# A change to a kernel

A Trainium2 kernel in Tile for eight cores. Each change is traced through the code before it is run; then its result is given, and at the end why.

## The inputs

From the reference program:

~~~python
D_MODEL = 1024
BATCH = 1
SEQ = 512
DEPTH = 1
GLA_HEADS = 4
GLA_QK = D_MODEL // 2
GLA_V = D_MODEL
GLA_DK = GLA_QK // GLA_HEADS
GLA_DV = GLA_V // GLA_HEADS
GLA_LOWRANK = 16
GLA_LOGIT_NORM = 16.0
HGRN_EXPAND = 128
HGRN_HEADS = D_MODEL // HGRN_EXPAND
HGRN_K = D_MODEL
HGRN_V = D_MODEL
HGRN_DV = HGRN_V // HGRN_HEADS
D_FF = ((8 * D_MODEL // 3 + 255) // 256) * 256
CONV_W = 3
CHUNK = 64
EPS = 1e-6
IN_SIZES = (GLA_QK, GLA_QK, GLA_V, GLA_V, GLA_LOWRANK,
            HGRN_K, HGRN_K, HGRN_V, HGRN_V, D_MODEL, D_MODEL)
D_IN = sum(IN_SIZES)
kernel_name = "hybrid_gla_hgrn2_convffn_adaln"
_drawn_inputs = setup_float32
def setup_float32(seed: int = 0) -> dict:
    key = jax.random.key(0)
    ks = jax.random.split(key, 20)
    def nrm(k, shape, scale):
        return jax.random.normal(k, shape, jnp.float32) * scale
    return {
        "x": nrm(ks[0], (BATCH, SEQ, D_MODEL), 1.0),
        "c": nrm(ks[1], (BATCH, D_MODEL), 1.0),
        "w_ada": nrm(ks[2], (DEPTH, D_MODEL, 6 * D_MODEL), 0.5 * D_MODEL ** -0.5),
        "b_ada": nrm(ks[3], (DEPTH, 6 * D_MODEL), 0.02),
        "norm_mix_w": 1.0 + nrm(ks[4], (DEPTH, D_MODEL), 0.02),
        "w_in": nrm(ks[5], (DEPTH, D_MODEL, D_IN), D_MODEL ** -0.5),
        "w_gk2": nrm(ks[6], (DEPTH, GLA_LOWRANK, GLA_QK), GLA_LOWRANK ** -0.5),
        "b_gk2": nrm(ks[7], (DEPTH, GLA_QK), 0.1),
        "gla_norm_w": 1.0 + nrm(ks[8], (DEPTH, GLA_DV), 0.02),
        "hgrn_lb": nrm(ks[9], (DEPTH + 1, HGRN_K), 0.1),
        "hgrn_norm_w": 1.0 + nrm(ks[10], (DEPTH, HGRN_DV), 0.02),
        "w_out": nrm(ks[11], (DEPTH, D_MODEL, D_MODEL), D_MODEL ** -0.5),
        "norm_ffn_w": 1.0 + nrm(ks[12], (DEPTH, D_MODEL), 0.02),
        "w_up": nrm(ks[13], (DEPTH, D_MODEL, 2 * D_FF), D_MODEL ** -0.5),
        "conv_w": nrm(ks[14], (DEPTH, CONV_W, 2 * D_FF), CONV_W ** -0.5),
        "conv_b": nrm(ks[15], (DEPTH, 2 * D_FF), 0.02),
        "w_down": nrm(ks[16], (DEPTH, D_FF, D_MODEL), D_FF ** -0.5),
        "final_norm_w": 1.0 + nrm(ks[17], (D_MODEL,), 0.02),
    }
def setup_float32(seed=0):
    import zlib
    import numpy as np
    out = dict(_drawn_inputs(seed))
    spreads = {}
    factors = {'b_ada': 2.736,
     'norm_mix_w': 8.0,
     'w_gk2': 2.728,
     'b_gk2': 8.0,
     'gla_norm_w': 27.145,
     'hgrn_lb': 8.0,
     'hgrn_norm_w': 22.985,
     'norm_ffn_w': 22.748,
     'conv_b': 21.99,
     'final_norm_w': 8.503}
    for name, (base, spread) in spreads.items():
        noise = np.random.default_rng([zlib.crc32(name.encode()), seed]).standard_normal(out[name].shape)
        drawn = base * np.exp(spread * noise) if base else spread * noise
        out[name] = __import__('jax').numpy.asarray(drawn.astype(out[name].dtype))
    for name, factor in factors.items():
        out[name] = (out[name] * factor).astype(out[name].dtype)
    return out
def setup_inputs():
    return {k: jnp.asarray(v).astype(jnp.bfloat16) for k, v in setup_float32(0).items()}
~~~

## The kernel

This version passes the check below.

~~~python
import numpy as np
import ml_dtypes
from concourse import mybir
import concourse.bass as bass
from concourse.alu_op_type import AluOpType as OP
BF = mybir.dt.bfloat16
F32 = mybir.dt.float32
ACT = mybir.ActivationFunctionType
AX = mybir.AxisListType
R8 = ("core_a", "core_b", "hbm")
R4 = ("core_a", "core_b")
EPS = 1e-6
OFF = dict(gq=0, gk=512, gv=1024, gg=2048, glr=3072, hq=3088, hf=4112, hi=5136, hg=6160, ma=7184, mb=8208)
def input_shard_spec():
    return {
        "c": (None, R8),
        "w_ada": (None, R8, None),
        "w_gk2": (None, None, R4),
        "b_gk2": (None, R4),
        "gla_norm_w": (None, "hbm"),
        "hgrn_lb": (None, R8),
    }
def kernel(tc, ins, outs):
    nc = tc.nc
    v, s, g, te = nc.vector, nc.scalar, nc.gpsimd, nc.tensor
    out = outs[0]
    NH, TN = 2, 256
    PC = ((0, 0, 32), (1, 0, 16), (1, 16, 16))
    pid = nc.sync.partition_id()
    ident_np = np.eye(128, dtype=np.float32).astype(ml_dtypes.bfloat16)
    pp_ = np.arange(128)[:, None] % 64
    mask_np = np.tile((np.arange(64)[None, :] >= pp_).astype(np.int16), (1, 4))
    sel_np = (np.arange(8)[:, None] // 2 == np.arange(8)[None, :] // 2).astype(np.float32) / 2
    ident_d = nc.inline_tensor(ident_np, name="c_ident")
    mask_d = nc.inline_tensor(mask_np, name="c_mask")
    sel_d = nc.inline_tensor(sel_np, name="c_sel")
    JM = ((0, 128), (1, 128), (2, 96))
    with tc.sbuf_pool(name="sb", bufs=1) as sb, tc.sbuf_pool(name="wk", bufs=1) as wk, \
            tc.psum_pool(name="ps", bufs=1) as ps, tc.manual_schedule(engines={
                mybir.EngineType.Activation, mybir.EngineType.SP, mybir.EngineType.DVE, mybir.EngineType.Pool, mybir.EngineType.PE}):
        def pj(name, shape=(128, 512), dt=F32):
            return ps.tile(list(shape), dt, name=name, tag="pj", bufs=3)
        def la(name, shape=(128, 512), dt=F32):
            return ps.tile(list(shape), dt, name=name, tag="la", bufs=2)
        def tl(name, shape, dt=F32, **kw):
            return sb.tile(list(shape), dt, name=name, **kw)
        def wt(name, shape, dt=F32, **kw):
            return wk.tile(list(shape), dt, name=name, **kw)
        c_sb = tl("c_sb", (128, 1), BF)
        c_act = tl("c_act", (128, 1), BF)
        wada = tl("wada", (128, 6144), BF, tag="wd")
        x_sb = tl("x_sb", (128, 4, 1024), BF, tag="xw")
        xo = tl("xo", (64, 1024), BF)
        xoT = tl("xoT", (128, 8, 64))
        hT = tl("hT", (128, 8, 512), BF)
        rowsA = tl("rowsA", (56, 128), BF)
        rowsB = tl("rowsB", (19, 128), BF)
        gt0 = tl("gt0", (1, 8))
        gt1 = tl("gt1", (1, 8))
        vec = tl("vec", (128, 80))
        cvr = tl("cvr", (8, 384), BF)
        cvv = tl("cvv", (128, 3, 8))
        ident = tl("ident", (128, 128), BF)
        mask = tl("mask", (128, 4, 64), mybir.dt.int16)
        rst = tl("rst", (128, 512))
        sel = tl("sel", (128, 8))
        wrow = tl("wrow", (128, 256), BF)
        one1024 = tl("one1024", (128, 128), BF)
        epsc = tl("epsc", (128, 1))
        wglr = tl("wglr", (128, 8, 32), BF)
        wgk0 = tl("wgk0", (16, 128), BF)
        wgs = tl("wgs", (128, 128), BF)
        whh = tl("whh", (128, 8, 2, 128), BF)
        wqk = tl("wqk", (128, 8, 2, 128), BF)
        wv = tl("wv", (128, 8, 2, 128), BF)
        wg = tl("wg", (128, 8, 4, 128), BF)
        wout = tl("wout", (128, 8, 1024), BF)
        wup = tl("wup", (128, 8, 2, 352), BF)
        adap = tl("adap", (128, 48))
        adag0 = tl("adag0", (128, 8, 16))
        adag1 = tl("adag1", (128, 8, 32))
        ada = tl("ada", (128, 48))
        ss = [tl(f"ss{h}", (128, 2)) for h in range(NH)]
        sx = [tl(f"sx{h}", (128, 2, 2)) for h in range(NH)]
        ssg = [tl(f"ssg{h}", (128, 8, 2)) for h in range(NH)]
        merged = [tl(f"merged{h}", (128, 8, 32), BF) for h in range(NH)]
        mg = [tl(f"mg{h}", (128, 8, 32), BF) for h in range(NH)]
        h2 = [[tl(f"h2{h}{i}", (128, 4, 32), BF) for i in range(2)] for h in range(NH)]
        H2 = [[tl(f"H2{h}{i}", (128, 8, 4, 32), BF) for i in range(2)] for h in range(NH)]
        hres = [tl(f"hres{h}", (128, 8, 32)) for h in range(NH)]
        hrs = [tl(f"hrs{h}", (128, 2, 8, 32), BF) for h in range(NH)]
        act = [[tl(f"act{p}{j}", (128, 8 * PC[p][2]), BF) for j in range(3)] for p in range(3)]
        pd = [[tl(f"pd{p}{q}", (128, 8, 4, PC[p][2]), BF) for q in range(2)] for p in range(3)]
        rv = [[tl(f"rv{p}{q}", (128, 8, 4, PC[p][2]), BF) for q in range(2)] for p in range(3)]
        fin = [tl(f"fin{h}", (128, 256), BF) for h in range(NH)]
        fin = [fin[0][:], fin[1][0:64], fin[1][64:128]]
        allt = [tl(f"allf{h}", (128, 8, 256), BF) for h in range(NH)]
        allf = [allt[0][:], allt[1][0:64], allt[1][64:128]]
        fmod = tl("fmod", (128, 8))
        gfb = tl("gfb", (128, 8), BF)
        identf = tl("identf", (128, 128))
        gfr = tl("gfr", (128, 1024), BF)
        shared = [adag0, adag1] + ssg + mg + H2[0] + H2[1] + rv[0] + rv[1] + rv[2] + allt
        with tc.collective(replica_groups=[list(range(8))], shared_outs=[t[:] for t in shared], sems=len(shared) + 4) as cc:
            semi = iter(cc.sems)
            def xchg(dst, src, **kw):
                sm = next(semi)
                n = cc.remote_dma_broadcast_einops(dst, src, remote_sem=sm, **kw)
                cc.wait_inc(sm, n, acquire=[dst])
            D = nc.sync.dma_start
            GD = nc.gpsimd.dma_start
            gate_i = [0]
            def gate(dep):
                i = gate_i[0]
                gate_i[0] += 1
                D(out=gt1[0:1, i:i + 1], in_=dep)
            D(out=c_sb[:], in_=ins["c"].rearrange("o p -> p o"))
            D(out=wada[:, 0:2048], in_=ins["w_ada"][0, :, 0:2048])
            D(out=rowsA[0:48, :], in_=ins["b_ada"][0].rearrange("(k p) -> k p", p=128))
            D(out=rowsA[48:56, :], in_=ins["norm_mix_w"][0].rearrange("(k p) -> k p", p=128))
            xr = ins["x"][0].rearrange("(a p) d -> p a d", p=128)
            for a in range(4):
                D(out=x_sb[:, a, :], in_=xr[:, a, :])
            W = ins["w_in"][0].rearrange("(k p) c -> p k c", p=128)
            GD(out=ident[:], in_=ident_d[:])
            g.memset(wglr[:], 0.0)
            GD(out=wgk0[:], in_=ins["w_gk2"][0])
            zz = tl("zz", (128, 128), BF)
            epsr = tl("epsr", (1, 128))
            oner = tl("oner", (1, 32))
            nhalf = tl("nhalf", (128, 1))
            g.memset(nhalf[:], -0.5)
            v.memset(epsr[:], EPS)
            v.memset(oner[:], 1.0)
            v.memset(cvr[:], 0.0)
            v.memset(zz[:], 0.0)
            v.memset(one1024[:], 1.0 / 1024)
            g.tensor_copy(identf[:], ident[:])
            v.memset(epsc[:], EPS)
            v.memset(wgs[:], 0.0)
            def warm(dep, n):
                pw = ps.tile([128, 512], F32, name="pw", tag="u", bufs=1)
                for _ in range(n):
                    te.matmul(pw[:], zz[:, 0:128], dep, start=True, stop=True)
            s.activation(c_act[:], c_sb[:], ACT.Silu)
            s.preload_act_table_set("natural_log_exp_and_others")
            rs = tl("rs", (128, 2, 4))
            lnx = tl("lnx", (128, 4))
            rstd = tl("rstd", (128, 4))
            pa = la("pa", (128, 16))
            for i in range(16):
                te.matmul(pa[:, i:i + 1], wada[:, i * 128:i * 128 + 128], c_act[:], start=True, stop=True)
            v.tensor_copy(adap[:, 0:16], pa[:])
            sm0 = next(semi)
            n0 = cc.remote_dma_broadcast_einops(adag0[:], adap[:, 0:16], remote_sem=sm0, repeat="R p f -> S p R f")
            g.tensor_copy(gt0[0:1, 0:1], adap[0:1, 0:1])
            GD(out=wglr[:, :, 0:16], in_=W[:, :, OFF["glr"]:OFF["glr"] + 16])
            gate(gt0[0:1, 0:1])
            cc.wait_inc(sm0, n0, acquire=[adag0[:]])
            pv = la("pv", (128, 80), BF)
            te.transpose(pv[:, 0:56], rowsA[:], ident[0:56, 0:56])
            dg = tl("dg", (128, 4, 128), BF)
            amod = tl("amod", (128, 8))
            PT = ("o", "la", "pj", "o", "la", "o", "la", "pj")
            pts = {}
            def x_sq(a):
                junk = wt("junk", (128, 1024), BF, tag="bd", bufs=2)
                s.activation(junk[:, 0:512], x_sb[:, a, 0:512], ACT.Square, accum_out=rs[:, 0, a:a + 1])
                v.scalar_tensor_tensor(junk[:, 512:1024], x_sb[:, a, 512:1024], 1.0, x_sb[:, a, 512:1024], op0=OP.mult, op1=OP.mult,
                                       accum_out=rs[:, 1, a:a + 1])
                v.tensor_tensor(rs[:, 0, a:a + 1], rs[:, 0, a:a + 1], rs[:, 1, a:a + 1], op=OP.add)
                if a < 3:
                    warm(x_sb[:, a, 0:512], 2)
            def x_rstd(a, n=1):
                s.activation(lnx[:, a:a + n], rs[:, 0, a:a + n], ACT.Ln, bias=epsc[:], scale=1.0 / 1024)
                s.activation(rstd[:, a:a + n], lnx[:, a:a + n], ACT.Exp, scale=-0.5)
            def x_dg(a):
                v.tensor_scalar(dg[:, a, :], ident[:], rstd[:, a:a + 1], None, op0=OP.mult)
            def x_pt(k, a):
                if k not in pts:
                    pts[k] = ps.tile([128, 512], F32, name="pt", tag=PT[k], bufs=dict(o=2, la=2, pj=3)[PT[k]])
                te.matmul(pts[k][:, a * 128:a * 128 + 128], x_sb[:, a, k * 128:k * 128 + 128], dg[:, a, :], start=True, stop=True)
            def x_ev(k):
                if k % 2 == 0:
                    v.tensor_scalar(hT[:, k, :], pts[k][:], amod[:, k:k + 1], ada[:, k:k + 1], op0=OP.mult, op1=OP.add)
                else:
                    s.activation(hT[:, k, :], pts[k][:], ACT.Identity, bias=ada[:, k:k + 1], scale=amod[:, k:k + 1])
            x_sq(0)
            x_sq(1)
            v.tensor_copy(vec[:, 0:56], pv[:, 0:56])
            x_rstd(0)
            x_sq(2)
            x_dg(0)
            x_sq(3)
            x_rstd(1, 2)
            x_rstd(3)
            x_dg(1)
            x_dg(2)
            v.tensor_reduce(ada[:, 0:16], adag0[:].rearrange("p r f -> p f r"), axis=AX.X, op=OP.add)
            v.tensor_tensor(ada[:, 0:16], ada[:, 0:16], vec[:, 0:16], op=OP.add)
            x_dg(3)
            v.scalar_tensor_tensor(amod[:], ada[:, 8:16], 1.0, vec[:, 48:56], op0=OP.add, op1=OP.mult)
            g.memset(rst[:], 1.0)
            g.memset(rst[:].rearrange("p (n u) -> p n u", u=64)[:, :, 0], 0.0)
            KK = [wt(f"KK{h}", (128, 2, 4, 128), BF) for h in range(NH)]
            scm = [wt(f"scm{h}", (128, 4, 128), BF) for h in range(NH)]
            for h in range(NH):
                g.memset(KK[h][:, :, :, 32:64], 0.0)
                g.memset(scm[h][:], 0.0)
            phf = pj("phf")
            phq = pj("phq")
            def hk(k, w, dst):
                te.matmul(dst[:], whh[:, k, w, :], hT[:, k, :], start=k == 0, stop=k == 7)
            for a in range(4):
                for k in range(5):
                    x_pt(k, a)
            warm(x_sb[:, 3, 0:512], 1)
            head = (pid // 2) * 128
            own = pid * 128
            cof = pid * 352
            def wl(dst, n, off):
                D(out=dst, in_=W[:, :, bass.ds(OFF[n] + off, 128)])
            wl(whh[:, :, 1, :], "hf", own)
            wl(whh[:, :, 0, :], "hq", own)
            D(out=rowsB[0:1, :], in_=ins["b_gk2"][:, :])
            D(out=rowsB[1:3, :], in_=ins["hgrn_lb"][:, :])
            D(out=rowsB[3:11, :], in_=ins["norm_ffn_w"][0].rearrange("(k p) -> k p", p=128))
            D(out=rowsB[11:19, :], in_=ins["final_norm_w"].rearrange("(k p) -> k p", p=128))
            wl(wqk[:, :, 1, :], "gk", head)
            wl(wqk[:, :, 0, :], "gq", head)
            wl(wv[:, :, 0, :], "gv", own)
            wl(wv[:, :, 1, :], "hi", own)
            for i, n in enumerate(("gg", "hg", "ma", "mb")):
                wl(wg[:, :, i, :], n, own)
            D(out=mask[:].rearrange("p a c -> p (a c)"), in_=mask_d[:])
            D(out=sel[:], in_=sel_d[bass.ds(pid, 1), :].broadcast_to([128, 8]))
            D(out=wrow[:, 0:128], in_=ins["gla_norm_w"][:, :].broadcast_to([128, 128]))
            D(out=wrow[:, 128:256], in_=ins["hgrn_norm_w"][:, :].broadcast_to([128, 128]))
            for a in range(2):
                D(out=wada[:, 2048 + a * 2048:4096 + a * 2048], in_=ins["w_ada"][0, :, 2048 + a * 2048:4096 + a * 2048])
            wdn = tl("wdn", (128, 4, 1024), BF, tag="xw")
            D(out=cvr[0:6, 0:352], in_=ins["conv_w"][0].rearrange("s (g c) -> (s g) c", g=2)[:, bass.ds(cof, 352)])
            D(out=cvr[6:8, 0:352], in_=ins["conv_b"][0].rearrange("(g c) -> g c", g=2)[:, bass.ds(cof, 352)])
            D(out=xo[0:32, :], in_=ins["x"][0, bass.ds(pid * 32, 32), :])
            for a in range(2):
                D(out=xo[32 + a * 16:48 + a * 16, :], in_=ins["x"][0, bass.ds(pid * 16 + 256 + a * 128, 16), :])
            wor = ins["w_out"][0].rearrange("(k p) d -> p k d", p=128)
            for k in range(0, 8, 2):
                D(out=wout[:, k:k + 2, :], in_=wor[:, k:k + 2, :])
            wur = ins["w_up"][0].rearrange("(k p) (g c) -> p k g c", p=128, g=2)
            def load_wup(k0, k1):
                for k in range(k0, k1, 2):
                    for gi in range(2):
                        D(out=wup[:, k:k + 2, gi, :], in_=wur[:, k:k + 2, gi, bass.ds(cof, 352)])
            load_wup(0, 2)
            for k in range(5):
                x_ev(k)
            for k in range(8):
                hk(k, 1, phf)
                if k < 3:
                    for a in range(4):
                        x_pt(k + 5, a)
                    x_ev(k + 5)
            s.preload_act_table_set("silu_and_others")
            pvb = la("pvb", (128, 20), BF)
            te.transpose(pvb[:, 0:19], rowsB[:], ident[0:19, 0:19])
            pg = la("pg")
            for k in range(8):
                jj = k % 4
                te.matmul(pg[32 * jj:32 * jj + 32, :], wglr[:, k, :], hT[:, k, :], start=k < 4, stop=k >= 4, tile_position=(0, 32 * jj))
            for k in range(8):
                hk(k, 0, phq)
            v.tensor_copy(vec[:, 72:75], pvb[:, 0:3])
            v.tensor_copy(vec[:, 56:72], pvb[:, 3:19])
            lbt = tl("lbt", (128, 6))
            v.tensor_tensor(lbt[:, 0:1], vec[:, 73:74], vec[:, 74:75], op=OP.subtract)
            s.activation(lbt[:, 1:2], lbt[:, 0:1], ACT.Tanh, scale=0.5)
            v.tensor_scalar(lbt[:, 2:3], lbt[:, 1:2], -0.25, 0.25, op0=OP.mult, op1=OP.add)
            v.tensor_scalar(lbt[:, 3:4], lbt[:, 1:2], 0.25, 0.75, op0=OP.mult, op1=OP.add)
            v.tensor_scalar(lbt[:, 4:5], lbt[:, 1:2], 0.25, -0.25, op0=OP.mult, op1=OP.add)
            bgk = tl("bgk", (128, 1))
            v.tensor_scalar(bgk[:], vec[:, 72:73], 1.0 / 16, None, op0=OP.mult)
            for j in range(4):
                v.tensor_scalar(wgs[32 * j:32 * j + 16, :], wgk0[:], 1.0 / 16, None, op0=OP.mult)
            def proj(dst, w):
                for k in range(8):
                    te.matmul(dst, w[:, k, :], hT[:, k, :], start=k == 0, stop=k == 7)
            glr = wt("glr", (128, 512), BF)
            pk = la("pk")
            th = wt("th", (128, 512))
            qs = wt("qs", (128, 512), BF)
            ab = wt("ab", (128, 512))
            mn = wt("mn", (128, 512))
            key = wt("key", (128, 512), BF)
            s.activation(th[:], phf[:], ACT.Tanh, scale=0.5)
            s.activation(qs[:], phq[:], ACT.Silu)
            s.preload_act_table_set("natural_log_exp_and_others")
            LG = wt("LG", (128, 2, 512))
            b = wt("b", (128, 2, 512))
            s.activation(LG[:, 1, :], th[:], ACT.Ln, bias=lbt[:, 3:4], scale=lbt[:, 2:3])
            v.tensor_copy(glr[:], pg[:])
            te.matmul(pk[:], wgs[:], glr[:], start=True, stop=True)
            v.tensor_scalar(key[:], th[:], lbt[:, 4:5], lbt[:, 2:3], op0=OP.mult, op1=OP.add)
            v.tensor_scalar(mn[:], pk[:], bgk[:], 0.0, op0=OP.add, op1=OP.min)
            s.activation(ab[:], pk[:], ACT.Abs, bias=bgk[:])
            s.activation(ab[:], ab[:], ACT.Exp, scale=-16.0)
            s.activation(ab[:], ab[:], ACT.Ln, bias=1.0)
            v.tensor_tensor_scan(b[:, 1, :], rst[:], LG[:, 1, :], 0.0, op0=OP.mult, op1=OP.add)
            vv = wt("vv", (128, 4, 256), BF)
            pvs = []
            def vvcp(a2):
                s.activation(vv[:, a2 * 2:a2 * 2 + 2, :], pvs[a2][:], ACT.Copy)
            pgk = ps.tile([128, 512], F32, name="pgk", tag="o", bufs=2)
            proj(pgk[:], wqk[:, :, 1, :])
            pgq = ps.tile([128, 512], F32, name="pgq", tag="o", bufs=2)
            proj(pgq[:], wqk[:, :, 0, :])
            for a2 in range(2):
                pvv = pj("pvv", (128, 2, 256))
                for a in range(2):
                    t0 = (a2 * 2 + a) * 128
                    for k in range(8):
                        te.matmul(pvv[:, a, :], hT[:, k, t0:t0 + 128], wv[:, k].rearrange("p g c -> p (g c)"), start=k == 0, stop=k == 7)
                pvs.append(pvv)
            e1 = wt("e1", (128, 2, 512), BF)
            e2 = wt("e2", (128, 2, 512), BF)
            qq = [wt(f"qq{h}", (128, 2, TN), BF) for h in range(NH)]
            kkf = [wt(f"kkf{h}", (128, 2, TN), BF) for h in range(NH)]
            qe = [wt(f"qe{h}", (128, 2, TN), BF) for h in range(NH)]
            kd = [wt(f"kd{h}", (128, 2, TN), BF) for h in range(NH)]
            ex = wt("ex", (128, 2, 48))
            sc_ = 128.0 ** -0.5
            def decay(hd):
                bh = b[:, hd, :]
                b4 = bh.rearrange("p (n u) -> p n u", u=32)
                bc = bh.rearrange("p (n u) -> p n u", u=64)
                bd = wt("bd", (128, 16, 32), bufs=2)
                v.tensor_tensor(bd[:], b4, b4[:, :, 15:16].broadcast_to([128, 16, 32]), op=OP.subtract)
                sm = wt("sm", (128, 48), bufs=2)
                g.tensor_copy(sm[:, 0:16], b4[:, :, 15])
                g.tensor_tensor(sm[:, 16:32].rearrange("p (n u) -> p n u", u=2),
                                bc[:, :, 63:64].broadcast_to([128, 8, 2]), bc[:, :, 15:48:32], op=OP.subtract)
                g.tensor_tensor(sm[:, 32:40], bc[:, :, 47], bc[:, :, 15], op=OP.subtract)
                g.tensor_copy(sm[:, 40:48], bc[:, :, 63])
                bdf = bd[:].rearrange("p n u -> p (n u)")
                s.activation(e2[:, hd, :], bdf, ACT.Exp, scale=-1.0)
                s.activation(e1[:, hd, :], bdf, ACT.Exp)
                s.activation(ex[:, hd, :], sm[:], ACT.Exp)
            def scaled_a(hd, h):
                cs = slice(h * TN, h * TN + TN)
                kh, qh, K = kkf[h][:, hd, :], qq[h][:, hd, :], KK[h]
                v.tensor_tensor(kh, (key if hd else pgk)[:, cs], e2[:, hd, cs], op=OP.mult)
                kk4 = kh.rearrange("p (n u) -> p n u", u=64)
                g.tensor_copy(K[:, hd, :, 0:32], kk4[:, :, 0:32])
                g.tensor_copy(K[:, hd, :, 96:128], kk4[:, :, 32:64])
                v.scalar_tensor_tensor(qh, (qs if hd else pgq)[:, cs], sc_, e1[:, hd, cs], op0=OP.mult, op1=OP.mult)
            def scaled_b(hd, h):
                exh = ex[:, hd, :]
                kh, qh, K = kkf[h][:, hd, :], qq[h][:, hd, :], KK[h]
                kk4 = kh.rearrange("p (n u) -> p n u", u=64)
                v.tensor_tensor(K[:, hd, :, 64:96], kk4[:, :, 0:32], exh[:, 32 + 4 * h:36 + 4 * h].unsqueeze(2).broadcast_to([128, 4, 32]), op=OP.mult)
                v.tensor_tensor(kd[h][:, hd, :].rearrange("p (n u) -> p n u", u=32), kh.rearrange("p (n u) -> p n u", u=32),
                                exh[:, 16 + 8 * h:24 + 8 * h].unsqueeze(2).broadcast_to([128, 8, 32]), op=OP.mult)
                (g if h else v).tensor_tensor(qe[h][:, hd, :].rearrange("p (n u) -> p n u", u=32), qh.rearrange("p (n u) -> p n u", u=32),
                                exh[:, 8 * h:8 * h + 8].unsqueeze(2).broadcast_to([128, 8, 32]), op=OP.mult)
            def scaled(hd, h):
                scaled_a(hd, h)
                scaled_b(hd, h)
            decay(1)
            g.tensor_scalar(wrow[:], wrow[:], 0.5, None, op0=OP.mult)
            vvcp(0)
            v.scalar_tensor_tensor(LG[:, 0, :], ab[:], -1.0 / 16, mn[:], op0=OP.mult, op1=OP.add)
            v.tensor_tensor_scan(b[:, 0, :], rst[:], LG[:, 0, :], 0.0, op0=OP.mult, op1=OP.add)
            decay(0)
            vvcp(1)
            s.preload_act_table_set("silu_and_others")
            scaled(1, 0)
            scaled(0, 0)
            def ada2_send():
                pb = la("pb", (128, 32))
                for i in range(32):
                    te.matmul(pb[:, i:i + 1], wada[:, 2048 + i * 128:2048 + i * 128 + 128], c_act[:], start=True, stop=True)
                v.tensor_copy(adap[:, 16:48], pb[:])
                xchg(adag1[:], adap[:, 16:48], repeat="R p f -> S p R f")
            S = {}
            G = [wt(f"G{h}", (128, 2, 256), BF) for h in range(NH)]
            def attn_a(h):
                pkt = la("pkt", (128, 2, 2, 128), BF)
                kdT = wt("kdT", (128, 2, 2, 128), BF, bufs=2)
                for hd in (1, 0):
                    for a in range(2):
                        te.transpose(pkt[:, hd, a, :], kd[h][:, hd, a * 128:a * 128 + 128], ident[:])
                psc = la("psc", (128, 2, 2, 64))
                for hd in (1, 0):
                    for c in range(4):
                        q0 = 64 * (c % 2)
                        te.matmul(psc[q0:q0 + 64, hd, c // 2, 0:32], KK[h][:, hd, c, 0:64], qq[h][:, hd, c * 64:c * 64 + 32], start=True, stop=True)
                        te.matmul(psc[q0:q0 + 64, hd, c // 2, 32:64], KK[h][:, hd, c, 64:128], qq[h][:, hd, c * 64 + 32:c * 64 + 64], start=True, stop=True)
                s.activation(kdT[:], pkt[:], ACT.Copy)
                sch = scm[h]
                for q0 in (0, 64):
                    v.copy_predicated(sch[q0:q0 + 64, :, q0:q0 + 64], mask[q0:q0 + 64], psc[q0:q0 + 64].rearrange("p a b c -> p (a b) c"))
                return kdT
            def attn_b(h, kdT, fill):
                sch = scm[h]
                oT = ps.tile([128, 2, 2, 128], F32, name="oT", tag="o", bufs=2)
                oTs[h] = oT
                U = [ps.tile([128, 4, 128], F32, name="U", tag="u", bufs=1), la("U1", (128, 4, 128))]
                for c in range(4):
                    for hd in (1, 0):
                        q0, ga = 64 * (c % 2), h * 2 + c // 2
                        te.matmul(U[c % 2][:, hd * 2 + c // 2, :], kdT[q0:q0 + 64, hd, c // 2, :], vv[q0:q0 + 64, ga, hd * 128:hd * 128 + 128], start=True, stop=True)
                for c in range(4):
                    for hd in (1, 0):
                        q0, gc, a = 64 * (c % 2), h * 4 + c, c // 2
                        prev = S.get((hd, gc))
                        dst = oT[q0:q0 + 64, a, hd, :]
                        te.matmul(dst, sch[:, hd * 2 + a, q0:q0 + 64], vv[:, h * 2 + a, hd * 128:hd * 128 + 128], start=True, stop=prev is None)
                        if prev is not None:
                            te.matmul(dst, qe[h][:, hd, c * 64:c * 64 + 64], prev[:], start=False, stop=True)
                        if gc < 7:
                            nx = tl(f"S{hd}{gc + 1}", (128, 128), BF)
                            u_ = U[c % 2][:, hd * 2 + a, :]
                            if prev is None:
                                s.activation(nx[:], u_, ACT.Copy)
                            else:
                                v.scalar_tensor_tensor(nx[:], prev[:], ex[:, hd, 40 + gc:41 + gc], u_, op0=OP.mult, op1=OP.add)
                            S[(hd, gc + 1)] = nx
                            yield
                    fill()
            sgs = {}
            def gates_mm(a):
                pgt = pj("pgt")
                sgs[a] = [pgt]
                for k in range(8):
                    te.matmul(pgt[:], hT[:, k, a * 128:a * 128 + 128], wg[:, k].rearrange("p g c -> p (g c)"), start=k == 0, stop=k == 7)
                    yield
            def gates_act(a):
                pgt = sgs[a][0]
                sg = wt("sg", (128, 256), BF, bufs=4)
                tm = wt("tm", (128, 256), BF, bufs=4)
                s.activation(sg[:], pgt[:, 0:256], ACT.Silu)
                s.activation(tm[:], pgt[:, 256:512], ACT.Tanh, scale=0.5)
                g.tensor_tensor(sg[:], sg[:], wrow[:], op=OP.mult)
                sgs[a] = [sg, tm]
            def gates_g(a):
                sg, tm = sgs[a]
                v.scalar_tensor_tensor(G[a // 2][:, a % 2, :], tm[:], 1.0, sg[:], op0=OP.add, op1=OP.mult)
            def run(*gens):
                gens = list(gens)
                while gens:
                    for q in list(gens):
                        try:
                            next(q)
                        except StopIteration:
                            gens.remove(q)
            def filler(gen, n):
                def f():
                    for _ in range(n):
                        next(gen, None)
                return f
            def stats(h, oT):
                for hd in (0, 1):
                    for a in range(2):
                        jq = wt("jq", (128, 128), BF, bufs=2)
                        s.activation(jq[:], oT[:, a, hd, :], ACT.Square, accum_out=sx[h][:, 1, a:a + 1] if hd else ss[h][:, a:a + 1])
                xchg(ssg[h][:], ss[h][:], repeat="R p f -> S p R f")
            def merge(h, oT):
                s8 = wt("s8", (128, 8, 2), bufs=2)
                rr = wt("rr", (128, 2, 2), bufs=2)
                v.tensor_tensor(s8[:], ssg[h][:], sel[:].unsqueeze(2).broadcast_to([128, 8, 2]), op=OP.mult)
                yield
                v.tensor_reduce(sx[h][:, 0, :], s8[:].rearrange("p r f -> p f r"), axis=AX.X, op=OP.add)
                if h == 0:
                    v.tensor_scalar(sx[h][:], sx[h][:], 1.0 / 128, EPS, op0=OP.mult, op1=OP.add)
                    g.tensor_tensor(rr[:], sx[h][:], nhalf[:].unsqueeze(2).broadcast_to([128, 2, 2]), op=OP.pow)
                else:
                    s.activation(rr[:], sx[h][:], ACT.Ln, bias=epsc[:], scale=1.0 / 128)
                    s.activation(rr[:], rr[:], ACT.Exp, scale=-0.5)
                yield
                pm = la("pm", (128, 2, 128), BF)
                m1 = [wt("m1", (128, 128), BF, bufs=2) for _ in range(2)]
                m2 = [wt("m2", (128, 128), BF, bufs=2) for _ in range(2)]
                for a in range(2):
                    v.scalar_tensor_tensor(m2[a][:], oT[:, a, 1, :], rr[:, 1, a:a + 1], G[h][:, a, 128:256], op0=OP.mult, op1=OP.mult)
                    yield
                    v.scalar_tensor_tensor(m1[a][:], oT[:, a, 0, :], rr[:, 0, a:a + 1], G[h][:, a, 0:128], op0=OP.mult, op1=OP.mult)
                    yield
                for a in range(2):
                    v.tensor_tensor(m1[a][:], m1[a][:], m2[a][:], op=OP.add)
                    te.transpose(pm[:, a, :], m1[a][:], ident[:])
                yield
                if h == 0:
                    v.tensor_copy(merged[h][:].rearrange("p r t -> p (r t)"), pm[:].rearrange("p a t -> p (a t)"))
                else:
                    v.tensor_copy(merged[h][:].rearrange("p r (a t) -> p r a t", a=2), pm[:].rearrange("p a (r t) -> p r a t", r=8))
                xchg(mg[h][:], merged[h][:], rearrange="R p S t -> S p R t")
                yield
            def bc8(ap, n):
                return ap.unsqueeze(2).broadcast_to([128, 8, n])
            def ada2_recv():
                v.tensor_reduce(ada[:, 16:48], adag1[:].rearrange("p r f -> p f r"), axis=AX.X, op=OP.add)
                v.tensor_tensor(ada[:, 16:48], ada[:, 16:48], vec[:, 16:48], op=OP.add)
                v.tensor_copy(gfb[:], ada[:, 40:48])
                v.scalar_tensor_tensor(fmod[:], ada[:, 32:40], 1.0, vec[:, 56:64], op0=OP.add, op1=OP.mult)
            def xo_conv():
                px = la("px", (128, 8, 64), BF)
                for k in range(8):
                    te.transpose(px[:, k, :], xo[:, k * 128:k * 128 + 128], ident[0:64, 0:64])
                s.activation(xoT[:], px[:], ACT.Copy)
                pc = la("pc", (128, 3, 8), BF)
                for j in range(3):
                    te.transpose(pc[:, j, :], cvr[:, j * 128:j * 128 + 128], ident[0:8, 0:8])
                s.activation(cvv[:], pc[:], ACT.Copy)
            pys = {}
            def post_mm(h):
                py = la("py", (128, 8, 32))
                pys[h] = py
                for j in range(8):
                    for r in range(8):
                        te.matmul(py[:, j, :], wout[:, r, j * 128:j * 128 + 128], mg[h][:, r, :], start=r == 0, stop=r == 7)
            def post(h, fill=lambda: None):
                py = pys[h]
                hr = hres[h][:]
                tmp = wt("tmp", (128, 8, 32), tag="y", bufs=2)
                v.tensor_tensor(tmp[:], py[:], bc8(ada[:, 16:24], 32), op=OP.mult)
                yield
                v.tensor_tensor(hr, tmp[:], xoT[:, :, h * 32:h * 32 + 32], op=OP.add)
                yield
                sq2 = wt("sq2", (128, 8, 32), BF, tag="sq3", bufs=2)
                s.activation(sq2[:], hr, ACT.Square)
                pq = la("pq", (128, 32))
                for j in range(8):
                    te.matmul(pq[:], one1024[:], sq2[:, j, :], start=j == 0, stop=j == 7)
                yield
                hA = wt("hA", (128, 8, 32), bufs=2)
                v.tensor_tensor(hA[:], hr, bc8(fmod[:], 32), op=OP.mult)
                fill()
                r2 = wt("r2", (128, 32), bufs=2)
                s.activation(r2[:], pq[:], ACT.Ln, bias=epsc[:])
                s.activation(r2[:], r2[:], ACT.Exp, scale=-0.5)
                for i in (0, 4):
                    v.tensor_tensor(hA[:, i:i + 4], hA[:, i:i + 4], r2[:].unsqueeze(1).broadcast_to([128, 4, 32]), op=OP.mult)
                yield
                for i in (0, 1):
                    v.tensor_tensor(h2[h][i][:], hA[:, 4 * i:4 * i + 4], ada[:, 24 + 4 * i:28 + 4 * i].unsqueeze(2).broadcast_to([128, 4, 32]), op=OP.add)
                    xchg(H2[h][i][:].rearrange("p r k t -> p r (k t)"), h2[h][i][:].rearrange("p k t -> p (k t)"), repeat="R p f -> S p R f")
                yield
            ub = {}
            pus, cah = {}, {}
            PEC = {(p, j): ((), (0,), ((), (0,), (0, 1))[j])[p] for p in range(3) for j in range(3)}
            def cw(j, gi, si):
                return cvv[0:JM[j][1], j, si * 2 + gi:si * 2 + gi + 1]
            dgws = []
            def diag_w(n, pool=False):
                if not dgws:
                    dgws.append(tl("dgw", (128, 18, 128), BF, tag="wd"))
                    dgws.append(iter(range(18)))
                for _ in range(n):
                    i = next(dgws[1])
                    j, gi, si = i // 6, i // 3 % 2, i % 3
                    sc = cvv[:, j, si * 2 + gi:si * 2 + gi + 1]
                    if pool:
                        g.tensor_scalar(dgws[0][:, i, :], ident[:], sc, None, op0=OP.mult)
                    else:
                        s.activation(dgws[0][:, i, :], ident[:], ACT.Copy, scale=sc)
            def up(p, j, mid=lambda: None):
                m = JM[j][1]
                h, t0, tn = PC[p]
                pu = pus[(p, j)] = pj("pu", (128, 2, 8 * tn))
                for i in range(2):
                    for gi in range(2):
                        for k in range(4 * i, 4 * i + 4):
                            te.matmul(pu[0:m, gi, :], wup[:, k, gi, j * 128:j * 128 + m], H2[h][i][:, :, k % 4, t0:t0 + tn],
                                      start=k == 0 and gi == 0, stop=k == 7 and gi == 1)
                        if (i, gi) == (1, 0):
                            mid()
            def conv(p, j, hook=lambda: None, fill=lambda: None):
                m, n = JM[j][1], 8 * PC[p][2]
                pu = pus[(p, j)]
                u = ub[(p, j)] = tl(f"ub{p}{j}", (128, 2, n + 2), BF)
                if p == 0:
                    g.memset(u[0:m, :, 0:2], 0.0)
                else:
                    pn = 8 * PC[p - 1][2]
                    g.tensor_copy(u[0:m, :, 0:2], ub[(p - 1, j)][0:m, :, pn:pn + 2])
                cas = cah[(p, j)] = [None if gi in PEC[(p, j)] else wt(f"ca{n}", (128, n), BF, bufs=4) for gi in range(2)]
                if 0 in PEC[(p, j)]:
                    s.activation(u[0:m, :, 2:n + 2], pu[0:m], ACT.Copy)
                else:
                    s.activation(u[0:m, 0, 2:n + 2], pu[0:m, 0, :], ACT.Copy)
                    s.activation(cas[0][0:m], pu[0:m, 0, :], ACT.Identity, bias=cw(j, 0, 3), scale=cw(j, 0, 2))
                    s.activation(u[0:m, 1, 2:n + 2], pu[0:m, 1, :], ACT.Copy)
                hook()
                if 1 not in PEC[(p, j)]:
                    g.tensor_scalar(cas[1][0:m], u[0:m, 1, 2:n + 2], cw(j, 1, 2), cw(j, 1, 3), op0=OP.mult, op1=OP.add)
                for gi in range(2):
                    if gi in PEC[(p, j)]:
                        continue
                    for si in (1, 0):
                        v.scalar_tensor_tensor(cas[gi][0:m], u[0:m, gi, si:si + n], cw(j, gi, si), cas[gi][0:m], op0=OP.mult, op1=OP.add)
                        fill()
            def conv_pe(p, j):
                m, n = JM[j][1], 8 * PC[p][2]
                for gi in PEC[(p, j)]:
                    for si in range(3):
                        te.matmul(pus[(p, j)][0:m, gi, :], dgws[0][0:m, j * 6 + gi * 3 + si, 0:m], ub[(p, j)][0:m, gi, si:si + n], start=si == 0, stop=si == 2)
            def ffn_act(p, j):
                m, n = JM[j][1], 8 * PC[p][2]
                sl = wt(f"sl{n}", (128, n), BF, bufs=2)
                pu, cas = pus[(p, j)], cah[(p, j)]
                if cas[0] is None:
                    s.activation(sl[0:m], pu[0:m, 0, :], ACT.Silu, bias=cw(j, 0, 3))
                else:
                    s.activation(sl[0:m], cas[0][0:m], ACT.Silu)
                if cas[1] is None:
                    v.scalar_tensor_tensor(act[p][j][0:m, :], pu[0:m, 1, :], cw(j, 1, 3), sl[0:m], op0=OP.add, op1=OP.mult)
                else:
                    v.tensor_tensor(act[p][j][0:m, :], sl[0:m], cas[1][0:m], op=OP.mult)
            pps = {}
            def down_mm(p, js):
                n = 8 * PC[p][2]
                ni = 512 // n
                if p not in pps:
                    pps[p] = [ps.tile([128, ni, n], F32, name="pp", tag=tg, bufs=nb)
                              for tg, nb in (("o", 2), ("o", 2), ("u", 1), ("pj", 3))[0:8 // ni]]
                for j in js:
                    m = JM[j][1]
                    for jd in range(8):
                        i = jd % ni
                        te.matmul(pps[p][jd // ni][:, i, :], wdn[0:m, j, jd * 128:jd * 128 + 128], act[p][j][0:m, :],
                                  start=j == 0 and i == 0, stop=j == 2 and i == ni - 1)
            def down_x(p):
                def send(q):
                    xchg(rv[p][q][:].rearrange("p r i t -> p r (i t)"), pd[p][q][:].rearrange("p r i t -> p r (i t)"),
                         rearrange="R p S f -> S p R f")
                if p:
                    for q in range(2):
                        src = pps[p][q][:].rearrange("p i (r t) -> p r i t", r=8)
                        if q and p == 2:
                            v.tensor_copy(pd[p][q][:], src)
                        else:
                            s.activation(pd[p][q][:], src, ACT.Copy)
                        send(q)
                    return
                for q in range(4):
                    dst = pd[p][q // 2][:, :, (q % 2) * 2:(q % 2) * 2 + 2, :]
                    src = pps[p][q][:].rearrange("p i (r t) -> p r i t", r=8)
                    if q % 2:
                        v.tensor_copy(dst, src)
                        send(q // 2)
                    else:
                        s.activation(dst, src, ACT.Copy)
            pdn = {}
            def after_send(i):
                g.memset(gt0[0:1, i:i + 1], 0.0)
                gate(gt0[0:1, i:i + 1])
            def load_wdn():
                D(out=wdn[:, 0:2, :], in_=ins["w_down"][0, bass.ds(cof, 256), :].rearrange("(j p) d -> p j d", p=128))
                D(out=wdn[0:96, 2, :], in_=ins["w_down"][0, bass.ds(cof + 256, 96), :])
            pgf = []
            def gf_mm():
                for q in range(2):
                    pgf.append(pj("pgf", (128, 512)))
                    for i in range(4):
                        te.matmul(pgf[q][:, i * 128:i * 128 + 128], gfb[:, q * 4 + i:q * 4 + i + 1].broadcast_to([128, 128]), ident[:], start=True, stop=True)
                        yield
            def gf_copy(q):
                s.activation(gfr[:, q * 512:q * 512 + 512], pgf[q][:], ACT.Copy)
            def gf_scale():
                for j, m in JM:
                    v.tensor_tensor(wdn[0:m, j, :], wdn[0:m, j, :], gfr[0:m, :], op=OP.mult)
                    yield
            def final_res(p):
                h, t0, tn = PC[p]
                py = pj("pdn", (128, 8, tn)) if p != 1 else ps.tile([128, 8, tn], F32, name="pdn", tag="u", bufs=1)
                pdn[p] = py
                for i in range(2):
                    te.matmul(py[:], ident[:], hrs[h][:, i, :, t0:t0 + tn], start=i == 0, stop=False)
            def res_split(h):
                g.tensor_copy(hrs[h][:, 0], hres[h][:])
                g.tensor_tensor(hrs[h][:, 1], hres[h][:], hrs[h][:, 0], op=OP.subtract)
            def final_mm(p):
                py = pdn[p]
                for q in range(2):
                    for r in range(8):
                        te.matmul(py[:, 4 * q:4 * q + 4, :], ident[:], rv[p][q][:, r, :, :], start=False, stop=q == 1 and r == 7)
            r3s = {}
            def final(p):
                h, t0, tn = PC[p]
                py = pdn[p]
                n = 4 * tn
                yb = wt(f"yb{tn}", (128, 2, tn, 4), BF, bufs=1)
                sq3 = wt(f"sq{tn}", (128, 8, tn), BF, tag="sq3" if tn == 32 else "sq16", bufs=2 if tn == 32 else 1)
                s.activation(sq3[:], py[:], ACT.Square)
                v.tensor_tensor(yb[:].rearrange("p i t q -> p q i t"), py[:].rearrange("p (q i) t -> p q i t", i=2),
                                vec[:, 64:72].rearrange("p (q i) -> p q i", i=2).unsqueeze(3).broadcast_to([128, 4, 2, tn]), op=OP.mult)
                yield
                pq = la("pq3", (n, tn))
                if p < 2:
                    te.matmul(pq[:], epsr[:, 0:n], oner[:, 0:tn], start=True, stop=False)
                for j in range(8):
                    te.matmul(pq[:], one1024[:, 0:n], sq3[:, j, :], start=p == 2 and j == 0, stop=j == 7)
                pf = la("pf", (n, 2, 128))
                for i in range(2):
                    te.matmul(pf[:, i, :], yb[:, i].rearrange("p t q -> p (t q)"), ident[:], start=True, stop=True)
                r3 = r3s[p] = wt("r3", (128, 2), bufs=2)
                jr = wt("jr", (128, 32), bufs=2)
                v.scalar_tensor_tensor(jr[0:n, 0:tn], pq[:], 1.0, tsel[0:n, 0:tn], op0=OP.mult, op1=OP.mult, accum_out=r3[0:n, 0:1])
                if p == 2:
                    s.activation(r3[0:n, 0:1], r3[0:n, 0:1], ACT.Ln, bias=epsc[0:n])
                    s.activation(r3[0:n, 1:2], r3[0:n, 0:1], ACT.Exp, scale=-0.5)
                else:
                    g.tensor_tensor(r3[0:n, 1:2], r3[0:n, 0:1], nhalf[0:n], op=OP.pow)
                yield
                v.tensor_scalar(fin[p], pf[:].rearrange("p i d -> p (i d)"), r3[0:n, 1:2], None, op0=OP.mult)
                yield
                for c in (0, 2 * tn):
                    xchg(allf[p][c:c + 2 * tn, :, :], fin[p][c:c + 2 * tn, :], repeat="R p f -> S p R f")
                row = (0, 256, 384)[p]
                for c, q in ((0, D), (2 * tn, nc.scalar.dma_start if p == 2 else D)):
                    if p == 0 and c:
                        yield
                    q(out=out[0, row:row + 8 * tn, :].rearrange("(r t) (q d) -> (t q) r d", r=8, q=4)[c:c + 2 * tn], in_=allf[p][c:c + 2 * tn, :, :])
                yield
            oTs = {}
            gen = {a: gates_mm(a) for a in range(4)}
            def gchain():
                for a in range(4):
                    yield from gen[a]
                    gates_act(a)
            gg = gchain()
            filler(gg, 5)()
            scaled_a(0, 1)
            kdT0 = attn_a(0)
            filler(gg, 3)()
            run(attn_b(0, kdT0, filler(gg, 2)))
            scaled(1, 1)
            scaled_b(0, 1)
            gates_g(0)
            stats(0, oTs[0])
            kdT1 = attn_a(1)
            filler(gg, 3)()
            ada2_send()
            after_send(1)
            load_wup(2, 8)
            b1 = attn_b(1, kdT1, filler(gg, 2))
            mr0 = merge(0, oTs[0])
            filler(b1, 5)()
            filler(mr0, 2)()
            run(b1)
            gates_g(1)
            filler(mr0, 5)()
            stats(1, oTs[1])
            filler(gg, 5)()
            run(mr0)
            run(gg)
            xo_conv()
            s.preload_act_table_set("natural_log_exp_and_others")
            after_send(2)
            load_wdn()
            ada2_recv()
            run(gf_mm())
            warm(hT[:, 0, :], 4)
            post_mm(0)
            gates_g(2)
            gates_g(3)
            mr1 = merge(1, oTs[1])
            filler(mr1, 6)()
            diag_w(5, True)
            p0 = post(0)
            next(p0)
            warm(hT[:, 0, :], 2)
            next(mr1)
            next(p0)
            run(mr1)
            diag_w(2, True)
            filler(p0, 2)()
            tsel = tl("tsel", (128, 32))
            run(p0)
            diag_w(6, True)
            gf_copy(0)
            gf_copy(1)
            diag_w(5)
            warm(hT[:, 0, :], 6)
            post_mm(1)
            v.tensor_reduce(tsel[:], identf[:].rearrange("p (t q) -> p t q", q=4), axis=AX.X, op=OP.add)
            gs = gf_scale()
            next(gs)
            p1 = post(1)
            filler(p1, 2)()
            up(0, 0, mid=lambda: next(p1))
            run(p1)
            run(gs)
            s.preload_act_table_set("silu_and_others")
            conv(0, 0)
            up(0, 1)
            conv(0, 1, lambda: ffn_act(0, 0))
            res_split(0)
            up(0, 2)
            conv(0, 2, lambda: ffn_act(0, 1))
            res_split(1)
            up(1, 0)
            down_mm(0, (0,))
            conv(1, 0)
            ffn_act(0, 2)
            up(1, 1)
            conv_pe(1, 0)
            down_mm(0, (1,))
            conv(1, 1, lambda: ffn_act(1, 0))
            up(1, 2)
            conv_pe(1, 1)
            down_mm(0, (2,))
            conv(1, 2, lambda: (ffn_act(1, 1), down_x(0)))
            up(2, 0)
            conv_pe(1, 2)
            conv(2, 0, lambda: ffn_act(1, 2))
            down_mm(1, (0, 1))
            final_res(0)
            final_mm(0)
            f0 = final(0)
            next(f0)
            up(2, 1)
            conv_pe(2, 0)
            filler(f0, 2)()
            conv(2, 1, lambda: ffn_act(2, 0))
            down_mm(1, (2,))
            down_x(1)
            next(f0)
            up(2, 2)
            conv_pe(2, 1)
            conv(2, 2, lambda: ffn_act(2, 1))
            final_res(1)
            down_mm(2, (0,))
            conv_pe(2, 2)
            ffn_act(2, 2)
            down_mm(2, (1,))
            final_res(2)
            final_mm(1)
            f1 = final(1)
            next(f1)
            down_mm(2, (2,))
            down_x(2)
            next(f1)
            gate(r3s[1][0:1, 0:1])
            run(f0)
            s.preload_act_table_set("natural_log_exp_and_others")
            run(f1)
            final_mm(2)
            run(final(2))
~~~

## The check

Each version is built for the chip and then run in the instruction-level simulator with its race detector on. The run must end, and the outputs must be finite and agree with the reference within bounds. A version can fail by a data race, a semaphore race, a deadlock, NaN or inf, wrong values, a read of memory that it has not written, or a refusal by the build. The simulator fills memory that was never written with NaN and refuses most reads of bytes that still belong to an earlier tile. Tile gives a tile its slot at its first write; tiles of one tag take their slots in the order in which the code first writes them, while other ready work may be reordered; a deadlock over slots is found when the kernel is built. The race detector takes semaphore waits and drains, with what follows from them, as order. Queue order serves between TensorE's matmuls and transposes, except in the row-tile case below; on another engine it does not order a compute instruction's write after an earlier compute instruction's read, whatever the distance. It also counts as data races, when nothing orders them, two engines on one PSUM bank and 32-partition quadrant, reads included; two matmuls from different row tiles of one tiling mode into one bank and quadrant; and two Pool instructions in which different Q7 cores both read or both write the same 16 partitions, the cores being counted from each operand's start partition. A wait on an engine's compute instruction covers its earlier compute instructions. Most reads of SBUF or PSUM bytes last written under another tensor's name are refused, padding included.

## Change 1, to the kernel above

~~~diff
--- before.py
+++ after.py
@@ -760,23 +760,23 @@
             load_wdn()
             ada2_recv()
             run(gf_mm())
-            warm(hT[:, 0, :], 4)
             post_mm(0)
             gates_g(2)
             gates_g(3)
             mr1 = merge(1, oTs[1])
-            filler(mr1, 6)()
-            diag_w(5, True)
+            filler(mr1, 2)()
+            diag_w(7, True)
             p0 = post(0)
             next(p0)
             warm(hT[:, 0, :], 2)
             next(mr1)
             next(p0)
-            run(mr1)
-            diag_w(2, True)
+            filler(mr1, 3)()
             filler(p0, 2)()
+            next(mr1)
             tsel = tl("tsel", (128, 32))
             run(p0)
+            run(mr1)
             diag_w(6, True)
             gf_copy(0)
             gf_copy(1)
~~~

### Trace

1. The diff has one hunk, in the tail after `run(gf_mm())`.
   - It drops `warm(hT[:, 0, :], 4)`, four matmuls into tag "u".
   - `filler(mr1, 6)` becomes 2 and `diag_w(5, True)` becomes 7.
   - `run(mr1)` and `diag_w(2, True)` give way to `filler(mr1, 3)`; a `next(mr1)` follows `filler(p0, 2)`, and `run(mr1)` follows `run(p0)`.
   - Touched: PSUM tags "la" and "u", tiles m1, m2, tmp, hA, r2, dgw, and the order in which `next(semi)` is called.

2. Removed warm. Its `pw` is written by TensorE and read by nobody. The tag "u" tile before it is `U` of `attn_b(1)`, read by ScalarE and VectorE for the S states. The remaining `warm(hT[:, 0, :], 2)` now takes that slot first, and its first write waits for U's release. It reads `zz` and `hT`, both long written. No other instruction read the removed tile.

3. Generator counts. `merge` yields after: s8 (1), reduce and rr (2), m2[0] (3), m1[0] (4), m2[1] (5), m1[1] (6), adds and transposes (7), copy and xchg (8). New calls: filler 2 reaches 2, `next` reaches 3, filler 3 reaches 6, `next` reaches 7, and `run` does 8 and the end. `post(0)`: tmp (1), hr (2), sq2 and pq (3), hA and r2 (4), h2 with two xchg (5). Calls: 1, 2, filler to 4, `run` to the end. Nothing is skipped and no bare `next` meets an exhausted generator.

4. Diagonals. `iter(range(18))` is consumed 7+6+5 = 18; before it was 5+2+6+5 = 18. All of `dgw` is still written before `conv_pe(1, 0)`, the first reader. `dgw` takes wada's tag "wd"; wada's last readers are the `pb` matmuls in `ada2_send()`, earlier. `cvv` comes from `xo_conv()`, also earlier. The `g.tensor_scalar` operands are SBUF from partition 0, so each Q7 core stays on its own partitions.

5. Do the two "la" slots now lock? First writes used to run px, pc, py0, pm, pq, py1; now they run px, pc, py0, pq, pm, py1. py0 takes px's bank, freed by the xoT copy. pq takes pc's bank, freed by the cvv copy. pm takes py0's bank, freed by the VectorE multiply into tmp, already issued at yield 1. py1 takes pq's bank, freed by the `r2` Ln, issued at p0's fourth step, ahead of pm's transposes. Each release precedes the writer needing it, so no slot is waited on from behind.

6. Engine queues under the manual schedule.
   - VectorE: s8, reduce, tmp, m2[0], hr, m1[0], m2[1], m1[1], hA, two hA*r2, two adds, two h2, merged copy.
   - ScalarE: rr Ln and Exp, sq2, r2 Ln and Exp.
   - TensorE: py0, warm, pq, pm, later py1.

   hA*r2 waits for r2, which waits for pq, then sq2, then hr, earlier on VectorE. m2[0] waits for rr, which waits for the reduce, earlier on VectorE. pm waits for the adds, whose predecessors need pq, and pq is before pm on TensorE. There is no cycle.

7. Exchanges. The old order was mg[1], H2[0][0], H2[0][1]; the new one is H2[0][0], H2[0][1], mg[1]. Each call takes its own semaphore from `semi`, in the same order on all eight cores. The calls total 2 ada + 2 ssg + 2 mg + 4 H2 + 6 rv + 6 final = 22, and `sems` is 18+4 = 22. Could a wait hold back its own supply? H2[0] needs mg[0] and ssg data, not mg[1] from a peer, so a wait for H2[0] placed ahead of the mg[1] send is met on every core. mg[1] is first read in `post_mm(1)`, after `run(mr1)`. mg and H2 buffers are written once by peers, with no earlier use.

8. Rings of small tiles. m1 and m2 have two bufs each; merge(0) finished with them at `run(mr0)`. In merge(1), both m1 and both m2 fill two slots and are read by the adds and transposes; no third instance follows. s8, rr, tmp, hA, r2 and sq2 keep their instance order, since post(1) still starts after `run(p0)`.

9. PSUM banks. The Trainium skill's PSUM page makes any two engines on one bank and quadrant at the same time a collision. The reuse of py0's bank by pm is closed by tmp's release.

10. Forecast: only the interleaving moves, with values unchanged. The riskiest access is the pq write ahead of pm in the two "la" banks; pc's release by the `cvv` copy closes it. The version should pass.

Verdict before the run: it passes the check (chance of passing: 94 in 100).

### Result

The version passed the check.

## Why change 1 passed

A near version read memory that it had not written, or went out of bounds:

~~~text
concourse.bass_interp.WorkerFailure: Worker process crashed during simulation: 1 (exit code 1), 2 (exit code 1), 3 (exit code 1), 4 (exit code 1), 5 (exit code 1), 6 (exit code 1), 7 (exit code 1), 8 (exit code 1)
Worker 1 raised RuntimeError: Attempt to read data for sbuf tensor dgw_950 (id: 177) accessed memory that's potentially conflicting with
- wada_109 (line 46, id: 8)
(The other workers' errors are in this exception's `raised`, and on stderr.)
~~~

From that version to this one:

~~~diff
--- before.py
+++ after.py
@@ -766,5 +766,5 @@
             mr1 = merge(1, oTs[1])
             filler(mr1, 2)()
-            diag_w(5, True)
+            diag_w(7, True)
             p0 = post(0)
             next(p0)
~~~

The change moves two Pool diagonal builds forward and spreads `merge(1)` between the stages of `post(0)`. The place where it could most easily have broken is the number of diagonals. `dgw` holds 18 slices and sits in tag "wd", where `wada` was; `conv_pe` reads slices by index. The calls are now `diag_w(7, True)`, `diag_w(6, True)` and `diag_w(5)`: 7+6+5 = 18, so every slice is written under the name `dgw`.

The near version had `diag_w(5, True)` in the first place, hence 5+6+5 = 16. Slices 16 and 17 (j=2, gi=1, si=1 and 2) kept `wada` bytes. `PEC[(2, 2)]` is (0, 1), so `conv_pe(2, 2)` reads both; no other call reads them, so the refused read is there, though the message names `dgw_950` against `wada_109` and no instruction. The rule, most reads of bytes last written under another tensor's name are refused, comes from the check and the message.

The "la" reorder holds as well: `pq` takes the bank of `pc`, and `pm` that of `py0`, each released by a reader issued earlier. The later mg[1] exchange is safe because its first readers, in `post_mm(1)`, come after `run(mr1)`, and its wait holds the accesses to that buffer.

On a chip. No chip run of this version is shown, and a pass in the simulator leaves that open.

The trace in hindsight. The forecast was right. Step 4 decided it: the count 7+6+5 = 18 is exactly what the near version misses at 16. Its words "before `conv_pe(1, 0)`, the first reader" hold: `PEC[(1, 0)]` is (0,), and no `conv_pe` call comes earlier. Step 8's "merge(0) finished with them at `run(mr0)`" names a call too late: in issue order `filler(mr0, 5)`, before it, already reaches the adds and transposes. Step 7's count of 22 recounts: 2+2+2+4+6+6. Step 2 is false in "read by ScalarE and VectorE": in `attn_b(1)` `prev` is never None, so VectorE alone reads that `U`, and ScalarE reads only the one of `attn_b(0)`; the wait for the slot's release, and with it the forecast, is unaffected. The pass settles the simulator's doubts about the "la" order and the moved exchange.

To carry over. When calls that draw from one shared iterator are split, moved or dropped, add up their counts against the slices later read, above all where the tile reuses another tile's slot.
